# A change to a kernel

A Trainium2 kernel in raw Bass. Each change is traced through the code before it is run; then its result is given, and at the end why.

## The inputs

From the reference program:

~~~python
D_MODEL = 1024
BATCH = 1
SEQ = 128
DEPTH = 2
DEC_BATCH = 1
DEC_SEQ = 128
PAST_LEN = 128
GRID_W = 64
MA_HEADS = 4
MA_DK = 128
MA_DV = 128
MA_CHUNK = 64
NA_HEADS = 8
NA_DH = 64
NA_KR_MAX = 8
NA_KC = 16
NA_QB = 16
NA_KB = NA_QB + NA_KC
CTX_QBLOCK = 128
HG_HEADS = 4
HG_DK = 128
HG_DV = 128
HG_CHUNK = 32
BRANCH_W = 512
MA_W = MA_HEADS * MA_DK
NA_W = NA_HEADS * NA_DH
HG_W = HG_HEADS * HG_DK
N_GROUPS = 4
EXP_PER_GROUP = 4
N_EXPERTS = N_GROUPS * EXP_PER_GROUP
TOP_K_INNER = 2
D_EXPERT = 512
ROPE_BASE = 10000.0
LN_EPS = 1e-5
RMS_EPS = 1e-6
DEEPNORM_ALPHA = (2 * DEPTH) ** 0.25
DEEPNORM_BETA = (8 * DEPTH) ** -0.25
IN_SIZES = (MA_W, MA_W, MA_HEADS * MA_DV, MA_HEADS * MA_DV,
            MA_HEADS, MA_HEADS, MA_HEADS, MA_HEADS,
            NA_W, NA_W, NA_W,
            HG_W, HG_W, HG_W, HG_HEADS * HG_DV, HG_HEADS * HG_DV,
            D_MODEL, D_MODEL, D_MODEL)
N_IN = sum(IN_SIZES)
kernel_name = "hybrid_mlstm_natten_hgrn2_hmoe_diffusion_step"
~~~

The reference program's inputs, by name, type and shape:

~~~text
x_prompt: float32 [1, 128, 1024]
x_sample: float32 [1, 128, 1024]
c: float32 [1, 1024]
cache_na_k: float32 [1, 2, 8, 128, 64]
cache_na_v: float32 [1, 2, 8, 128, 64]
state_mlstm_C: float32 [1, 2, 2, 4, 128, 128]
state_mlstm_n: float32 [1, 2, 2, 4, 128]
state_mlstm_m: float32 [1, 2, 2, 4]
state_hgrn: float32 [1, 2, 2, 4, 128, 128]
c_ctx: float32 [1024]
w_mod: float32 [2, 1024, 6144]
b_mod: float32 [2, 6144]
w_in: float32 [2, 1024, 9232]
b_in: float32 [2, 9232]
mlstm_fbias: float32 [2, 2, 4]
hgrn_lb_logits: float32 [2, 2, 512]
na_rpb: float32 [2, 8, 15, 31]
w_branch: float32 [2, 3, 512, 1024]
w_out: float32 [2, 1024, 1024]
ln_g: float32 [2, 2, 1024]
ln_b: float32 [2, 2, 1024]
w_rg: float32 [2, 1024, 4]
w_re: float32 [2, 1024, 16]
w_e1: float32 [2, 16, 1024, 512]
w_e3: float32 [2, 16, 1024, 512]
w_e2: float32 [2, 16, 512, 1024]
~~~

## The kernel

This version passes the check below. Parts that the changes do not touch are left out, as marked.

~~~python
from contextlib import ExitStack
import numpy as np
import concourse.bass as bass
from concourse import mybir
F32 = mybir.dt.float32
BF16 = mybir.dt.bfloat16
U8 = mybir.dt.uint8
I32 = mybir.dt.int32
ALU = mybir.AluOpType
ACT = mybir.ActivationFunctionType
X = mybir.AxisListType.X
P = 128
D = 1024
DEPTH = 2
G = 2
KT = D // P
W = 512
# ... lines 18 to 21 left out
NE = 16
FE = 512
# ... lines 24 to 32 left out
N_MOD, N_IN, N_BR, N_OUT = 12, 18, 3, 2
MOD_SLOT = list(range(N_MOD))
IN_SLOT = [N_MOD + c for c in range(N_IN)]
FIRST_EXPERT_SLOT = N_MOD + N_IN + N_BR + N_OUT
SLOTS = FIRST_EXPERT_SLOT + 3 * NE
CAP = P // 2
# ... lines 39 to 76 left out
def stream_slot(kind, l, i):
    at = {"mod": MOD_SLOT, "in": IN_SLOT}.get(kind, list(range(N_MOD + N_IN + (N_BR if kind == "out" else 0), SLOTS)))
    return l * SLOTS + at[i]
def fields(sizes):
    at, out = 0, {}
# ... lines 82 to 90 left out
LDATA, N_LDATA = fields([("C0", 2 * W), ("S0", 2 * W), ("rpb", 2 * W), ("ck", W), ("cv", W), ("w_gates", KT * MROWS),
# ... lines 92 to 114 left out
def plan(rounds, first, needs):
    at, q = [], first
# ... lines 117 to 128 left out
FAST = list(range(13, N_IN))
# ... lines 130 to 133 left out
READ = {"C11 first": 1, "C11": 2, "C12 first": 3, "C22 first": 4, "C12 second": 5, "C22": 6, "C12": 7}
# ... lines 135 to 142 left out
def build(nc, dram, out):
    ctx = ExitStack()
    with ctx:
        def sb(name, shape, dt=F32):
            return ctx.enter_context(nc.sbuf_tensor(name, shape, dt))
        def sem(name):
            return ctx.enter_context(nc.semaphore(name))
# ... lines 150 to 166 left out
        tbuf = sb("tbuf", [P, 8 * W])
# ... lines 168 to 188 left out
        brT = tbuf[:, 0:4 * W].rearrange("p (b k t) -> p b k t", b=2, k=BT)
        em = tbuf[:, 0:2 * W].rearrange("p (d n) -> p d n", d=2)
        dg = tbuf[:, 2 * W:4 * W].rearrange("p (d n) -> p d n", d=2)
        am = tbuf[:, 4 * W:5 * W]
        qTa = tbuf[:, 5 * W:6 * W]
        kTa = tbuf[:, 6 * W:7 * W]
        hs = tbuf[:, 7 * W:8 * W]
        na_s, na_pT, na_cT, na_k_back = em, dg, am, hs
        na_o = [qTa, kTa]
        parts = tbuf[:, 0:G * P]
        chf = ch[:, :, :, :].rearrange("p g c n -> p (g c n)")
        y_part = chf[:, 0:4 * W].rearrange("p (g n) -> p g n", g=G)
        h2tok = chf[:, 4 * W:8 * W].rearrange("p (g n) -> p g n", g=G)
        xgT = tbuf[:, 0:2 * W].rearrange("p (k s) -> p k s", k=KT)
# ... lines 203 to 211 stand in the diff
        h2_rest = hbuf[:, 10 * W:12 * W]
        rank = tbuf[:, 6 * W:6 * W + G * NE].rearrange("p (g n) -> p g n", g=G)
        sent = tbuf[:, 6 * W + 32:6 * W + 32 + G * NE].rearrange("p (g n) -> p g n", g=G)
        most = tbuf[:, 6 * W + 80:6 * W + 81]
        mod_scratch = mod[:, 0, 0, 0:KT * G].rearrange("p (k g) -> p k g", k=KT)
        ahead_slot = [chf[:, 8 * W:8 * W + SLOT], chf[:, 16 * W:16 * W + SLOT]]
        early_slot = [hbuf[:, 0:SLOT], tbuf[:, 0:SLOT], chf[:, 8 * W:8 * W + SLOT], chf[:, 16 * W:16 * W + SLOT]]
        mod_half = [chf[:, 0:SLOT // 2], hbuf[:, 0:SLOT // 2]]
# ... lines 220 to 260 left out
        gw = small(G, NE)
        psum = ctx.enter_context(nc.psum_tensor("psum", [P, 8, W], F32))
# ... lines 263 to 268 left out
        Y_MOE = [(2, 3), (6, 7)]
        UP, XG, OUT = (0, 1), 4, 5
        MODS = 5
        def bank(b, n=1):
            return psum[:, b, :] if n == 1 else psum[:, b:b + n, :]
# ... lines 274 to 278 left out
        def totals(half):
            if half == 1:
                return f_T
            at = 9 * W + 2 * (W - 2 * W // half)
# ... lines 283 to 297 left out
        ident = c_("ident")
# ... lines 299 to 324 left out
        slot_used = sem("slot_used")
# ... lines 326 to 381 left out
        pick_ready = sem("pick_ready")
        gathered = sem("gathered")
        xg_ready = sem("xg_ready")
        up_exp = sem("up_exp")
        hid_ready = sem("hid_ready")
        hid_turned = sem("hid_turned")
        hidT_ready = sem("hidT_ready")
        sel_ready = sem("sel_ready")
# ... lines 390 to 395 stand in the diff
        dve_tick, pool_tick, act_tick, pe_tick, sp_tick = (sem(f"{n}_tick") for n in ("dve", "pool", "act", "pe", "sp"))
        ticks = {nc.vector: dve_tick, nc.scalar: act_tick, nc.tensor: pe_tick, nc.sync: sp_tick}
        kv_stored = sem("kv_stored")
        state_stored = sem("state_stored")
        hgrn_stored = sem("hgrn_stored")
        y_stored = sem("y_stored")
        N_STATE = 4 * 16
        class Chain:
            def __init__(self, eng, s, per, index=0):
                self.eng, self.s, self.per, self.index, self.n = eng, s, per, index, 0
            def __call__(self, ins, alone=None):
# ... lines 407 to 409 left out
                if alone is not None:
                    self.eng.sem_inc(alone, 1)
            def close(self):
                assert self.n <= self.per, (self.s, self.n)
                if self.n < self.per:
                    self.eng.sem_inc(self.s, self.per - self.n)
# ... lines 416 to 454 left out
        def used_e(l, p, e, j):
            return p * (3 * NE) + e * 3 + (BASE[l] + RING + FIRST_EXPERT[l] + j + 1)
        def ring_e(l, j):
            return j
        def arrived_e(l, p, e, j):
            before = LOADED[l][j] + FIRST_EXPERT[l] // RING
            if isinstance(p, int) and p == 0:
                per = 16 * EXPERT_LOADS[j] // NE
                return e * per + (before * 16 + per)
            return p * (NE * 16) + e * 16 + (before + EXPERT_LOADS[j] + 1 - NE) * 16
        def step(l, p, e):
            return l * STEPS + p * NE + (e + 1)
        def credit(eng, counts):
# ... lines 468 to 475 stand in the diff
                eng.sem_inc(s, (PASSES - 1) * NE * per)
        def fullest_expert(eng, l):
            eng.wait_ge(fullest_ready, l + 1)
            eng.sem_inc(ticks[eng], 1)
            return eng.value_load(fullest[0:1, 0:1], min_val=0, max_val=G * P)
        def further_passes(eng, n, one_pass, otherwise):
# ... lines 482 to 504 left out
        def _(sp):
            def load(l, i):
                kind, item_l, n = RING_ORDER[l][i]
                j = i % RING
                sp.wait_ge(slot_used, BASE[l] + (i + 1))
                if kind == "none":
                    sp.sem_inc(slot_loaded[j], 16)
# ... lines 512 to 527 left out
            def first_chunk(i):
                j = i % RING
                source = dram["stream"][stream_slot("in", 0, 0)]
                sp.wait_ge(slot_used, BASE[0] + (i + 1))
# ... lines 532 to 543 left out
            for l in range(DEPTH):
# ... lines 545 to 581 left out
                def expert_slot(p, e, j, used_at):
                    r = ring_e(l, j)
                    sp.wait_ge(slot_used, used_at)
                    sp.dma_start(ring[:, r, :], dram["stream"][e * 3 + (l * SLOTS + FIRST_EXPERT_SLOT + j)]).then_inc(slot_loaded[r], 16)
                def even_slot(e, j, used_at):
                    sp.wait_ge(slot_used, used_at)
# ... lines 588 to 606 left out
                def no_pass():
                    for j in range(3):
                        sp.wait_ge(slot_loaded[ring_e(l, j)], arrived_e(l, 1, -1, j))
                        sp.sem_inc(slot_loaded[ring_e(l, j)], (PASSES - 1) * 16 * NE)
                first_pass()
                if l + 1 < DEPTH:
                    for j, m in enumerate(LAYER_MODS):
                        sp.wait_ge(slot_used, used_e(l, 0, NE - 2, j))
# ... lines 615 to 625 left out
        def _(pe):
            pe.sem_inc(slot_used, RING)
# ... lines 628 to 638 left out
            def turn_x(l, sub, g, at):
                pe.wait_ge(x_ready, l * 4 + (2 * sub + g + 1))
                for b in range(2):
                    turn(at + b, x[:, g, b * W:(b + 1) * W]).then_inc(xt_filled, 1)
# ... lines 643 to 672 left out
            def mod_columns(layers, b):
                for l in layers:
                    for j in range(4):
                        at = 4 * (l - layers[0]) + j
# ... lines 677 to 679 left out
            for l in range(DEPTH):
                def h_round(n):
# ... lines 682 to 686 left out
                    if kind in ("prep", "silu", "gate"):
                        pe.sem_inc(h_pe, 1)
# ... lines 689 to 825 left out
                def product(c, p):
                    first, before = c == FAST[0], max(c - 1, FAST[0])
# ... lines 828 to 832 left out
                    if p == "S2 T2":
                        pe.wait_ge(a_summed, l + 1)
                        pe.wait_ge(b_summed, summed(l, c, "T2"))
                        pe.wait_ge(product_read, evacuated(l, c, "C11 first"))
# ... lines 837 to 841 left out
                    if p == "S3 T3":
                        pe.wait_ge(b_summed, summed(l, c, "T3"))
                        pe.wait_ge(product_read, evacuated(l, c, "C12 first"))
# ... lines 845 to 854 left out
                    mm.then_inc(slot_used if p == "S4 B22" else product_filled, 1)
                def fast_mod(c):
# ... lines 857 to 859 left out
                    mod_products(w, m, FAST_MODS, True, True).then_inc(slot_used, 1)
                for q in ([0, 2, 1, 3] if l == 0 else [0, 1, 2, 3]) + list(range(4, QUARTERS)):
# ... lines 862 to 898 left out
                    if part:
                        mm.then_inc(slot_used if g else proj_filled, 1)
                    if q % 4 == 3 and c in MODS_AFTER[l]:
# ... lines 902 to 904 left out
                        mod_products(w, m, MODS, True, True).then_inc(slot_used, 1)
                pe.wait_ge(br_ready, l * 3 + 2)
                turn_branch(2)
                for b in range(N_BR):
# ... lines 909 to 913 left out
                    for g in range(G):
                        if (b, g) == (0, 1):
                            pe.wait_ge(proj_read, proj(l, N_IN - 1, 1))
                        for hf in range(2):
                            if b:
                                pe.wait_ge(br_added, l * 12 + (4 * (b - 1) + 2 * g + hf + 1))
# ... lines 920 to 922 left out
                            mm.then_inc(slot_used if (g, hf) == (1, 1) else br_filled, 1)
# ... lines 924 to 928 left out
                def out_proj(g, hf):
# ... lines 930 to 933 left out
                    mm.then_inc(slot_used if g else out_filled, 1)
# ... lines 935 to 974 left out
                pe.matmul(psum[:, T, NE:2 * NE], rest[1], sent[:, 1, :], start=False, stop=True).then_inc(ranked, 1)
                pe.matmul(psum[:, T + 1, 0:NE], ones, sent[:, 0, :], start=True, stop=False)
                pe.matmul(psum[:, T + 1, 0:NE], ones, sent[:, 1, :], start=False, stop=True).then_inc(totalled, 1)
                pe.wait_ge(h2_ready, l * 4 + 4)
                w_down = ring[:, ring_e(l, 2), :].rearrange("p (k n) -> p k n", k=BT)
                halves_of = [slice(0, CAP), slice(CAP, P)]
                def gather_split(n, part, at, first=False):
                    pe.wait_ge(pick_ready, n + 2)
                    pe.wait_ge(xg_ready, n + part if at == XG else n)
                    if first:
                        pe.wait_ge(h2_split, l * G + G)
                    for j in range(4):
                        for g in range(G):
                            for s in range(3):
                                mm = pe.matmul(psum[:, at, j * P:(j + 1) * P], h2_parts[:, s, g, (4 * part + j) * P:(4 * part + j + 1) * P],
                                               e_pick_b[:, g, :], start=((g, s) == (0, 0)), stop=((g, s) == (G - 1, 2)))
                    mm.then_inc(gathered, 1)
                def gather(n, part, at):
                    pe.wait_ge(pick_ready, n + 2)
                    pe.wait_ge(xg_ready, n + part if at == XG else n)
                    for j in range(4):
                        for g in range(G):
                            mm = pe.matmul(psum[:, at, j * P:(j + 1) * P], h2tok[:, g, (4 * part + j) * P:(4 * part + j + 1) * P],
                                           e_pick[:, g, :], start=(g == 0), stop=(g == G - 1))
                    mm.then_inc(gathered, 1)
                def up(j, p, e, i, ahead=False, rest=None):
                    if ahead:
                        pe.wait_ge(ahead_loaded[j], e * 8 + (l * (NE // 2 * 16) + 16))
                        w_up = ahead_slot[j].rearrange("p (k n) -> p k n", k=KT)
                    else:
                        pe.wait_ge(slot_loaded[ring_e(l, j)], arrived_e(l, p, e + i, j))
                        w_up = ring[:, ring_e(l, j), :].rearrange("p (k n) -> p k n", k=KT)
                    for k in range(KT):
                        if rest is not None and k == KT // 2:
                            pe.wait_ge(xg_ready, rest)
                        for hf in range(2):
# ... lines 1011 to 1019 stand in the diff
                        n = step(l, p, e + i)
                        up(1, p, e, i, ahead=i == 0 and isinstance(p, int))
# ... lines 1022 to 1040 stand in the diff
                        pe.wait_ge(selT_ready, n + 1)
                        pe.wait_ge(slot_loaded[ring_e(l, 2)], arrived_e(l, p, e + i, 2))
                        for k in range(BT):
                            for hf in range(2):
                                mm = pe.matmul(psum[halves_of[hf], OUT, :], ehidT[:, (k % 2) * P + (k // 2) * CAP:(k % 2) * P + (k // 2) * CAP + CAP],
                                               w_down[:, k, hf * W:(hf + 1) * W], start=(k == 0), stop=(k == BT - 1))
                        mm.then_inc(slot_used, 1)
                        if i == 0:
                            up(0, p, e, 1)
# ... lines 1050 to 1062 stand in the diff
                    up(0, p, 0, 0, ahead=isinstance(p, int), rest=n + 2)
                    pair(p, 0, first=True)
                    with pe.Fori(2, NE - 3, 2) as e:
                        pair(p, e)
                    n_fullest = fullest_expert(pe, l) if isinstance(p, int) else None
                    pair(p, NE - 2, last=True)
                    return n_fullest
                def no_pass():
                    pe.wait_ge(slot_used, used_e(l, 1, 0, -1))
                    pe.sem_inc(slot_used, (PASSES - 1) * 3 * NE)
# ... lines 1073 to 1077 left out
        def _(act):
            credit(act, ACT_STEP)
# ... lines 1080 to 1082 left out
            def modulate(l, sub, g, at, both=1):
                act.wait_ge(mod_ready, l + sub + 1)
                act.wait_ge(xt_filled, l * 8 + (4 * sub + 2 * g + 2))
                for j in range(4):
                    scale, shift = (mod[:, l, j, r:r + 1] for r in (mod_row(SCALE[sub], 1, g), mod_row(SHIFT[sub], 1, g)))
                    ins = act.activation(hT[:, 4 + j, g * P:(g + 1) * P], psum[:, at + 1, j * P:(j + 1) * P], ACT.Identity,
                                         scale=scale, bias=shift)
                ins.then_inc(xt_read_act, both)
            for l in range(DEPTH):
# ... lines 1092 to 1094 left out
                def h_round(n):
                    kind, g, i = H_ROUNDS[n]
                    act.wait_ge(h_pe, l * NH + (n + 1))
                    if kind == "prep":
# ... lines 1099 to 1104 left out
                        act.sem_inc(h_act, 1)
                    elif kind == "silu":
                        act.wait_ge(h_forget, l * G + (g + 1))
                        act.activation(qk[:, K_F::3, :], f_T, ACT.Copy, scale=-1.0, bias=1.0).then_inc(h_act, 1)
                    elif kind == "level":
                        if i < NL:
                            if i:
                                act.wait_ge(h_widened, (l * G + g) * (2 * NL - 2) + 2 * i)
                            act.activation(k_x.rearrange("p (m s n) -> p m s n", s=2, n=1 << i), crossing(K_F, K_B, 1 << i, slice(0, W)),
                                           ACT.Copy).then_inc(h_act, 1)
                        else:
                            act.sem_inc(h_act, 1)
                    elif kind == "keys":
                        act.activation(k_tok, bank(EX, 2), ACT.Copy).then_inc(h_act, 1)
# ... lines 1119 to 1133 left out
                def t_round(n):
                    kind, g, i = T_ROUNDS[n]
                    act.wait_ge(t_pe, l * NT + (n + 1))
                    if kind == "gates":
                        act.activation(parts, psum[:, T, 0:G * P], ACT.Copy).then_inc(t_act, 1)
# ... lines 1139 to 1154 left out
                    elif kind == "turn":
                        act.activation(kTa, bank(T + 1), ACT.Copy, scale=QSCALE).then_inc(t_act, 1)
                    elif kind == "state":
# ... lines 1158 to 1160 left out
                        act.sem_inc(t_act, 1)
                    elif kind == "norm_state":
# ... lines 1163 to 1167 left out
                        act.sem_inc(t_act, 1)
# ... lines 1169 to 1176 left out
                    elif kind == "na_back":
# ... lines 1178 to 1180 left out
                        act.sem_inc(t_act, 1)
                    elif kind == "na_cache":
                        act.activation(na_cT, bank(T), ACT.Copy).then_inc(t_act, 1)
# ... lines 1184 to 1193 left out
                    elif kind == "na_probs" and g == 1:
                        act.activation(na_pT[:, 1, :], bank(T + 1), ACT.Copy).then_inc(t_act, 1)
                    else:
                        act.sem_inc(t_act, 1)
# ... lines 1198 to 1201 left out
                def branch_out(b):
                    act.wait_ge(br_turned, l * 3 + (b + 1))
                    if b == 2:
                        act.wait_ge(slot_used, used(l, AT[l]["branch", l, 0]))
                    act.activation(tbuf[:, (b % 2) * 1024:(b % 2) * 1024 + 1024].rearrange("p (b n) -> p b n", b=2),
                                   bank(TURNED[b], 2), ACT.Copy).then_inc(br_ready, 1)
# ... lines 1208 to 1239 left out
                act.sem_inc(gates_ready, 1)
                act.wait_ge(kv_stored, l * 32 + 32)
                branch_out(2)
                for g in range(G):
                    for b in range(2):
                        act.wait_ge(yt_filled, l * 4 + (2 * g + b + 1))
                        act.activation(hT[:, 4 * b:4 * b + 4, g * P:(g + 1) * P],
                                       bank(4 + 2 * g + b).rearrange("p (k n) -> p k n", k=4), ACT.Copy).then_inc(yt_ready, 1)
# ... lines 1248 to 1251 left out
                def tokens_back(g):
                    for b in range(2):
                        act.wait_ge(h2_turned, l * 4 + (2 * g + b + 1))
                        act.activation(h2tok[:, g, b * W:(b + 1) * W], bank(2 * b + g), ACT.Copy).then_inc(h2_ready, 1)
# ... lines 1256 to 1264 left out
                def middle(g):
                    act.wait_ge(h2_left, l * G + (g + 1))
                    act.activation(h2_parts[:, 1, g, :], h2_rest, ACT.Copy).then_inc(h2_middle, 1)
                def sigmoid_exp(n, p, e):
                    act.wait_ge(slot_used, used_e(l, p, e, 0))
                    act.wait_ge(hid_ready, n)
                    act.activation(esig, psum[:, UP[0], 0:FE // 2], ACT.Exp, scale=-1.0).then_inc(up_exp, 1)
                def pair(p, e, first=False, last=False):
                    for i in range(2):
                        n = step(l, p, e + i)
# ... lines 1275 to 1291 stand in the diff
                    act.wait_ge(spread, step(l, p, 0) * 4)
                    if isinstance(p, int):
                        act.wait_ge(h2_ready, l * 4 + 4)
                        act.wait_ge(x_ready, l * 4 + 4)
                        act.activation(h2_parts[:, 0, :, :], h2tok, ACT.Copy).then_inc(h2_high, 1)
                    sigmoid_exp(step(l, p, 0), p, 0)
                    pair(p, 0, first=True)
                    with act.Fori(2, NE - 3, 2) as e:
                        pair(p, e)
                    n_fullest = fullest_expert(act, l) if isinstance(p, int) else None
                    pair(p, NE - 2, last=True)
                    return n_fullest
                def no_pass():
                    skip(act, l, ACT_STEP)
                further_passes(act, expert_pass(0), expert_pass, no_pass)
                for g in range(G):
                    norm_scale(1, g)
                    if l + 1 < DEPTH:
                        modulate(l + 1, 0, g, 2 + 2 * g)
                        if g == 0:
                            act.wait_ge(layer_mods_filled, 1)
                            act.activation(sig, bank(1), ACT.Copy).then_inc(layer_mods_copied, 1)
                link.close()
        @block.vector
        def _(dve):
            tt, ts, stt = dve.tensor_tensor, dve.tensor_scalar, dve.scalar_tensor_tensor
            dve.sem_inc(ldata_free, 1)
            dve.sem_inc(x_ready, G)
            dve.sem_inc(proj_read, 2 * RING)
# ... lines 1321 to 1326 left out
            ts(mod_scratch, mod_scratch, 1.0, None, ALU.add).then_inc(dve_tick, 1)
# ... lines 1328 to 1331 left out
            for l in range(DEPTH):
# ... lines 1333 to 1367 left out
                def h_round(n):
                    kind, g, i = H_ROUNDS[n]
                    dve.wait_ge(h_pe, l * NH + (n + 1))
                    if kind == "prep":
                        dve.wait_ge(h_exp, l * (3 * G) + (2 * g + 1))
                        ts(hsig, hsig, 1.0, LN_MAX, ALU.add, ALU.min).then_inc(h_plus, 1)
                        dve.sem_inc(h_dve, 1)
# ... lines 1375 to 1383 left out
                    elif kind == "level":
                        if i == 0:
                            tt(heads(att), heads(bank(PP)), over_heads(ident), ALU.mult).then_inc(h_dve, 1)
# ... lines 1387 to 1391 left out
                    elif kind == "keys":
                        dve.sem_inc(h_dve, 1)
                    elif kind == "out":
# ... lines 1395 to 1397 left out
                        ts(h4, h4, 1.0 / DK, RMS_EPS, ALU.mult, ALU.add).then_inc(h_square, 1)
                        dve.wait_ge(h_act, l * NH + (n + 1))
                        tt(heads(o_norm[:, g, :]), heads(o_sb), over_cols(h4b), ALU.mult).then_inc(h_dve, 1)
                    elif kind == "gate":
                        s = hbuf[:, 0:W]
                        dve.wait_ge(h_exp, l * (3 * G) + (2 * G + g + 1))
                        ts(s, s, 1.0, LN_MAX, ALU.add, ALU.min).then_inc(h_plus, 1)
# ... lines 1405 to 1407 left out
                def t_round(n):
                    kind, g, i = T_ROUNDS[n]
                    dve.wait_ge(t_pe, l * NT + (n + 1))
                    if kind == "forget":
# ... lines 1412 to 1421 left out
                        ts(fn, fn, 1.0, None, ALU.add).then_inc(t_half, 1)
                        link(ts(fz, fz, 0.0, None, ALU.min))
                        dve.wait_ge(t_act, l * NT + (n + 1))
                        tt(lf, fz, fn, ALU.subtract).then_inc(t_dve, 1)
                    elif kind == "cumsum":
                        flat = [v.rearrange("p d g h -> p (d g h)") for v in (bc, ig)]
                        link(dve.tensor_copy(flat[0], psum[:, T, 0:16]))
                        tt(flat[1], flat[1], flat[0], ALU.subtract).then_inc(t_dve, 1)
# ... lines 1430 to 1434 left out
                    elif kind == "decay":
                        for d in range(2):
                            ins = tt(heads(em[:, d, :]), over_heads(mask[1 - d]), heads(bank(T + d)), ALU.subtract)
                            if g == 0:
                                last = (P - 1) * (1 - d)
# ... lines 1440 to 1442 left out
                        dve.sem_inc(t_dve, 1)
# ... lines 1444 to 1479 left out
                    elif kind == "gate":
                        dve.wait_ge(t_back, l * 3 + (g + 2))
                        ts(am, am, 1.0, LN_MAX, ALU.add, ALU.min).then_inc(t_half, 1)
                        dve.wait_ge(t_act, l * NT + (n + 1))
                        tt(ch[:, g, AO, :], am, hs, ALU.mult).then_inc(t_dve, 1)
                    elif kind == "na_scores":
                        s = heads(na_s[:, 0, :])
                        if g == 0:
                            link(dve.tensor_reduce(n_mx, heads(bank(T)), X, ALU.max))
                            ts(n_mb, n_mx, -NSCALE, None, ALU.mult).then_inc(t_half, 1)
                        else:
# ... lines 1491 to 1494 left out
                            ts(n_mb, n_mx, -1.0, None, ALU.mult).then_inc(t_half, 1)
                        dve.sem_inc(t_dve, 1)
# ... lines 1497 to 1505 left out
                    else:
                        dve.sem_inc(t_dve, 1)
                def a_sums():
# ... lines 1509 to 1512 left out
                    tt(a_sum["S4"], a_block("A12"), a_sum["S2"], ALU.subtract).then_inc(a_summed, 1)
                def first_sums(c):
                    chunk_arrived(dve, l, c)
                    block = lambda name: b_block(l, c, name)
                    tt(b_sum["T1"], block("B12"), block("B11"), ALU.subtract).then_inc(b_summed, 1)
                    dve.wait_ge(b_summed, summed(l, c, "T1"))
                    tt(b_sum["T2"], block("B22"), b_sum["T1"], ALU.subtract).then_inc(b_summed, 1)
                def fast_part(c, part):
# ... lines 1521 to 1526 left out
                    if part == 0:
# ... lines 1528 to 1530 left out
                        tt(b_sum["T3"], block("B22"), block("B12"), ALU.subtract).then_inc(b_summed, 1)
# ... lines 1532 to 1534 left out
                    if part == 1:
# ... lines 1536 to 1538 left out
                        tt(b_sum["T4"], block("B21"), b_sum["T2"], ALU.subtract).then_inc(b_summed, 1)
# ... lines 1540 to 1543 left out
                    if part == 2:
# ... lines 1545 to 1548 left out
                        dve.wait_ge(slot_used, used(l, AT[l]["in", l, c]))
                        tt(out(1, 2), out(1, 2), p_("S4 B22"), ALU.add).then_inc(product_read, 1)
                    if part == 3:
                        if c in MODS_AFTER[l]:
                            lm, m = MODS_AFTER[l][c]
                            dve.wait_ge(slot_used, used(l, AT[l]["mod", lm, m]))
# ... lines 1555 to 1557 left out
                        dve.sem_inc(proj_read, 1)
# ... lines 1559 to 1562 left out
                for q in range(QUARTERS):
# ... lines 1564 to 1584 left out
                    elif q % 2:
                        if g:
                            dve.wait_ge(slot_used, used(l, AT[l]["in", l, c]))
# ... lines 1588 to 1600 left out
                        if g and c in MODS_AFTER[l]:
                            lm, m = MODS_AFTER[l][c]
                            dve.wait_ge(slot_used, used(l, AT[l]["mod", lm, m]))
# ... lines 1604 to 1614 left out
                for b in range(3):
                    for g in range(G):
                        for hf in range(2):
                            n = 2 * g + hf
                            if n == 3:
                                dve.wait_ge(slot_used, used(l, AT[l]["branch", l, b]))
# ... lines 1621 to 1624 left out
                            if b == 0:
                                tt(yh, bank(BR_BANK[g] + hf), gate, ALU.mult).then_inc(br_added, 1)
# ... lines 1627 to 1630 left out
                def residual(sub, g, hf):
                    if sub == 0:
                        if g:
                            dve.wait_ge(slot_used, used(l, AT[l]["out", l, hf]))
                        else:
                            dve.wait_ge(out_filled, l * 2 + (hf + 1))
                        src = bank(2 * hf + g)
                    else:
                        dve.wait_ge(spread, (l * PASSES + 1) * (NE * 4) + (2 * g + hf + 1))
# ... lines 1640 to 1647 left out
                def normalise(sub, g):
                    link(dve.bn_aggr(bn2[:, g, :], bn6[:, g, :, :].rearrange("p a b -> p (a b)")))
                    ts(rstd[:, g, :], bn2[:, g, 1:2], LN_EPS, None, ALU.add).then_inc(ln_var, 1)
# ... lines 1651 to 1672 left out
                tt(r_d, lg[:, :, 0:4], r_mx.unsqueeze(2).to_broadcast([P, G, 4]), ALU.subtract).then_inc(rt_half, 1)
                link(tt(r_x, lg[:, :, 4:20].rearrange("p g (a b) -> p g a b", a=4), r_sel.unsqueeze(3).to_broadcast([P, G, 4, 4]), ALU.mult))
                link(dve.tensor_reduce(r_le, r_x.rearrange("p g a b -> p g b a"), X, ALU.add))
# ... lines 1676 to 1681 left out
                tt(r_e, r_m2, r_m1, ALU.subtract).then_inc(rt_half, 1)
# ... lines 1683 to 1688 left out
                sums = psum[:, T, 0:G * NE].rearrange("p (a n) -> p a n", a=G)
                link(stt(out=rank, in0=sums[:, 0:G, :], scalar=1.0, in1=sent, op0=ALU.add, op1=ALU.mult))
                def weights():
                    dve.wait_ge(rt_exp, l * 2 + 1)
                    link(dve.tensor_reduce(r_p, r_d, X, ALU.add))
                    link(dve.reciprocal(r_p, r_p))
                    dve.wait_ge(rt_exp, l * 2 + 2)
                    link(ts(r_w, r_e, 1.0, None, ALU.add))
                    link(dve.reciprocal(r_w, r_w))
                    link(tt(r_w, r_w, r_p, ALU.mult))
                    link(tt(r_e, r_e, r_w, ALU.mult))
                    link(tt(r_o1, r_o1, r_w.unsqueeze(2).to_broadcast([P, G, 4]), ALU.mult))
                    link(tt(r_o2, r_o2, r_e.unsqueeze(2).to_broadcast([P, G, 4]), ALU.mult))
# ... lines 1702 to 1707 stand in the diff
                    ts(fullest[:, :], most, 0.0, None, ALU.add).then_inc(fullest_ready, 1)
                def split_tokens(g):
                    dve.wait_ge(h2_high, l + 1)
                    dve.wait_ge(h2_split, l * G + g)
                    tt(h2_rest, h2tok[:, g, :], h2_parts[:, 0, g, :], ALU.subtract).then_inc(h2_left, 1)
                    dve.wait_ge(h2_left, l * G + (g + 1))
                    dve.wait_ge(h2_middle, l * G + (g + 1))
                    tt(h2_parts[:, 2, g, :], h2_rest, h2_parts[:, 1, g, :], ALU.subtract).then_inc(h2_split, 1)
                def pick_pair(n, e, out=e_pick):
                    dve.wait_ge(gathered, n)
                    for i in range(2):
                        for g in range(G):
                            ins = ts(out[:, g, i * CAP:(i + 1) * CAP], c_("iota"), rank[:, g, bass.ds(e + i, 1)], None, ALU.is_equal)
# ... lines 1721 to 1730 stand in the diff
                def silu(n):
                    mlink = Chain(dve, moe_chain, 3, n)
                    dve.wait_ge(up_exp, n + 1)
                    mlink(ts(esig, esig, 1.0, None, ALU.add))
                    mlink(dve.reciprocal(esig, esig))
                    mlink(tt(esig, esig, psum[:, UP[0], 0:FE // 2], ALU.mult))
                def pair(p, e, first=False, last=False):
                    for i in range(2):
                        n = step(l, p, e + i)
                        dve.wait_ge(slot_used, used_e(l, p, e + i, 1))
                        dve.wait_ge(hid_turned, n)
                        tt(ehid, esig, psum[:, UP[1], 0:FE // 2], ALU.mult).then_inc(hid_ready, 1)
                        if i == 0:
                            select(n + 1, e + 1)
# ... lines 1745 to 1750 stand in the diff
                            if first and isinstance(p, int):
                                for g in range(G):
                                    link(ts(x[:, g, :], x[:, g, :], ALPHA, None, ALU.mult))
                        elif not last:
# ... lines 1755 to 1761 stand in the diff
                    tokens_in(n, 0, XG)
                    tokens_in(n + 1, 1, OUT)
                    if isinstance(p, int):
                        weights()
                    select(n, 0)
                    silu(n)
                    pair(p, 0, first=True)
                    dve.sem_inc(dve_tick, 1)
                    with dve.Fori(2, NE - 3, 2) as e:
                        pair(p, e)
                    n_fullest = fullest_expert(dve, l) if isinstance(p, int) else None
                    pair(p, NE - 2, last=True)
                    return n_fullest
                def next_pass(p):
                    dve.wait_ge(ln_loaded, l * 64 + 64)
                    dve.wait_ge(spread, step(l, p, 0) * 4)
                    parts = [(g, slice(hf * W, (hf + 1) * W), bank(Y_MOE[g][hf])) for g in range(G) for hf in range(2)]
                    for i, (g, cols, src) in enumerate(parts):
                        tt(y_part[:, g, cols], src, gate_b[1][:, 2 * (i % 2) + g, :], ALU.mult)
                    ts(rank, rank, -float(CAP), None, ALU.add).then_inc(rank_moved, 1)
# ... lines 1782 to 1785 left out
                    dve.wait_ge(spread, step(l, p, NE) * 4)
                    dve.sem_inc(dve_tick, 1)
                def no_pass():
                    dve.sem_inc(rank_moved, PASSES - 1)
# ... lines 1790 to 1802 left out
        def _(pool):
            tt = pool.tensor_tensor
            pool.wait_ge(const_loaded, 16)
            for l in range(DEPTH):
                link = Chain(pool, pool_chain, 64, l)
                pool.wait_ge(ldata_loaded, l * 16 + 16)
                def h_round(n):
# ... lines 1810 to 1824 left out
                    else:
                        pool.sem_inc(h_pool, 1)
                def t_round(n):
                    kind, g, i = T_ROUNDS[n]
                    pool.wait_ge(t_pe, l * NT + (n + 1))
                    if kind == "max":
                        pool.wait_ge(t_dve, l * NT + (n + 1))
                        tt(mt[:, :, g, :], bc[:, :, g, :], mx[:, :, g, :], ALU.add)
                        tt(wi[:, :, g, :], m0[:, :, g, :], mx[:, :, g, :], ALU.subtract).then_inc(t_pool, 1)
                    elif kind == "read_b" and g == 0:
                        pool.sem_inc(pool_tick, 1)
# ... lines 1836 to 1839 left out
                    else:
                        pool.sem_inc(t_pool, 1)
# ... lines 1842 to 1856 left out
                def sigmoid_plus(c, g):
                    pool.wait_ge(sig_exp, l * 12 + ((c - 12) * 2 + g + 1))
                    pool.sem_inc(pool_tick, 1)
# ... lines 1860 to 1920 left out
def kernel(**inputs):
# ... lines 1922 to 1935 left out
    for l in range(DEPTH):
# ... lines 1937 to 1950 left out
        def put(name, a):
            at, n = LDATA[name]
# ... lines 1953 to 2000 left out
~~~

## The check

Each version is built for the chip and then run in the instruction-level simulator with its race detector on. The run must end, and the outputs must be finite and agree with the reference within bounds. A version can fail by a data race, a semaphore race, a deadlock, NaN or inf, wrong values, a read of memory that it has not written, or a refusal by the build. The simulator fills memory that was never written with NaN and refuses most reads of bytes that still belong to an earlier tile.

## Change 1, to the kernel above

~~~diff
--- before.py
+++ after.py
@@ -203,9 +203,16 @@
         esig = tbuf[:, 2 * W:2 * W + FE // 2]
         ehid = tbuf[:, 2 * W + FE // 2:3 * W]
         ehidT = tbuf[:, 3 * W:3 * W + FE // 2]
-        e_sel = tbuf[:, 3 * W + FE // 2:4 * W].rearrange("p (g n) -> p g n", g=G)
+        e_sel = tbuf[:, 3 * W + FE // 2:3 * W + FE // 2 + G * P // 2].bitcast(BF16).rearrange("p (g n) -> p g n", g=G)
         e_out = tbuf[:, 4 * W:5 * W]
-        e_selT = [tbuf[:, at:at + G * P].rearrange("p (g n) -> p g n", g=G) for at in (5 * W, 7 * W)]
+        e_selT = [tbuf[:, at:at + G * P // 2].bitcast(BF16).rearrange("p (g n) -> p g n", g=G) for at in (5 * W, 7 * W)]
+        e_selT_last = tbuf[:, 7 * W:7 * W + G * P].rearrange("p (g n) -> p g n", g=G)
+        e_parts = chf[:, 0:3 * W // 2].bitcast(BF16).rearrange("p (s n) -> p s n", s=3)
+        ident_b = tbuf[:, 6 * W + 96:6 * W + 96 + P // 2].bitcast(BF16)
+        gw_parts = tbuf[:, 6 * W + 160:6 * W + 160 + 2 * G * NE].bitcast(BF16).rearrange("p (g n s) -> p g n s", g=G, s=4)
+        gw_rest = tbuf[:, 6 * W + 224:6 * W + 224 + G * NE].rearrange("p (g n) -> p g n", g=G)
+        e_weight = tbuf[:, 6 * W + 256:6 * W + 256 + 2 * G].bitcast(BF16).rearrange("p (g s) -> p g s", g=G)
+        slot_weight = tbuf[:, 6 * W + 264:6 * W + 265]
         e_pick = tbuf[:, 5 * W + G * P:5 * W + 2 * G * P].rearrange("p (g n) -> p g n", g=G)
         e_pick_b = tbuf[:, 7 * W + G * P:7 * W + G * P + G * P // 2].bitcast(BF16).rearrange("p (g n) -> p g n", g=G)
         h2_parts = hbuf[:, 4 * W:10 * W].bitcast(BF16).rearrange("p (s g n) -> p s g n", s=3, g=G)
@@ -390,6 +397,9 @@
         sel_turned = sem("sel_turned")
         selT_ready = sem("selT_ready")
         eout_ready = sem("eout_ready")
+        slot_weight_read = sem("slot_weight_read")
+        out_read = sem("out_read")
+        out_high, out_left, out_middle = sem("out_high"), sem("out_left"), sem("out_middle")
         spread = sem("spread")
         dve_chain, pool_chain, act_chain = sem("dve_chain"), sem("pool_chain"), sem("act_chain")
         moe_chain = sem("moe_chain")
@@ -468,8 +478,9 @@
             for s, per in counts:
                 eng.sem_inc(s, per)
         PE_STEP = ((gathered, 1), (sel_turned, 1), (hid_turned, 1), (spread, 4))
-        ACT_STEP = ((up_exp, 1), (selT_ready, 1), (hidT_ready, 1), (eout_ready, 1))
-        DVE_STEP = ((pick_ready, 1), (sel_ready, 1), (xg_ready, 1), (hid_ready, 1), (moe_chain, 3))
+        ACT_STEP = ((up_exp, 1), (selT_ready, 1), (hidT_ready, 1), (out_high, 1), (out_middle, 1))
+        DVE_STEP = ((pick_ready, 1), (sel_ready, 1), (xg_ready, 1), (hid_ready, 1), (moe_chain, 3),
+                    (slot_weight_read, 1), (out_read, 1), (out_left, 1), (eout_ready, 1))
         def skip(eng, l, counts):
             for s, per in counts:
                 eng.wait_ge(s, (l * PASSES + 1) * (NE * per) + per)
@@ -1011,9 +1022,15 @@
                             mm = pe.matmul(psum[halves_of[hf], UP[j], 0:FE // 2], xgT[:, k, halves_of[i]], w_up[:, k, hf * (FE // 2):(hf + 1) * (FE // 2)],
                                            start=(k == 0), stop=(k == KT - 1))
                     mm.then_inc(slot_used, 1)
-                def spread_group(n, i, g, opens=False, closes=False):
+                def spread_group(i, g, opens=False):
+                    for s in range(3):
+                        for hf in range(2):
+                            mm = pe.matmul(bank(Y_MOE[g][hf]), e_selT[i][halves_of[hf], g, :], e_parts[halves_of[hf], s, :], start=opens and s == 0, stop=False)
+                            if s == 2:
+                                mm.then_inc(spread, 1)
+                def spread_last(g):
                     for hf in range(2):
-                        pe.matmul(bank(Y_MOE[g][hf]), e_selT[i][halves_of[hf], g, :], e_out[halves_of[hf], :], start=opens, stop=closes)\
+                        pe.matmul(bank(Y_MOE[g][hf]), e_selT_last[halves_of[hf], g, :], e_out[halves_of[hf], :], start=False, stop=True)\
                           .then_inc(spread, 1)
                 def pair(p, e, first=False, last=False):
                     for i in range(2):
@@ -1022,19 +1039,22 @@
                         if i == 1 and not last:
                             gather_split(n + 1, 0, XG, first=first and isinstance(p, int))
                         pe.wait_ge(sel_ready, n + 1)
-                        pe.wait_ge(eout_ready, n)
+                        pe.wait_ge(out_read, n)
                         for g in range(G):
-                            mm = pe.transpose(psum[:, OUT, g * P:(g + 1) * P], e_sel[:, g, :], ident)
+                            pe.matmul(psum[:, OUT, g * P:(g + 1) * P], e_sel[:, g, :], ident_b, start=True, stop=True)
+                        for g in range(G):
+                            mm = pe.matmul(psum[:, UP[1], FE // 2:FE // 2 + 3], e_sel[:, g, :], e_weight[:, g, 0:3], start=(g == 0), stop=(g == G - 1))
                         mm.then_inc(sel_turned, 1)
-                        if i == 0 and not first:
+                        if not (first and i == 0):
                             pe.wait_ge(selT_ready, n)
-                            spread_group(n - 1, 1, 0)
+                            pe.wait_ge(eout_ready, n)
+                            spread_group(1 - i, 0, opens=first)
                         pe.wait_ge(hid_ready, n + 1)
                         for j in range(2):
                             mm = pe.transpose(psum[:, UP[0], j * P:(j + 1) * P], ehid[:, j * P:(j + 1) * P], ident)
                         mm.then_inc(hid_turned, 1)
-                        if i == 0 and not first:
-                            spread_group(n - 1, 1, 1)
+                        if not (first and i == 0):
+                            spread_group(1 - i, 1, opens=first)
                         if i == 1 and not last:
                             gather_split(n + 1, 1, XG)
                         pe.wait_ge(hidT_ready, n + 1)
@@ -1050,13 +1070,13 @@
                         elif not last:
                             pe.wait_ge(xg_ready, n + 3)
                             up(0, p, e + 2, 0, ahead=isinstance(p, int))
-                        if i == 0 or last:
-                            pe.wait_ge(eout_ready, n + 1)
+                        else:
+                            pe.wait_ge(out_read, n + 1)
                             for g in range(G):
-                                spread_group(n, i, g, opens=first and i == 0, closes=last and i == 1)
+                                spread_last(g)
                 def expert_pass(p):
                     n = step(l, p, 0)
-                    pe.wait_ge(eout_ready, n)
+                    pe.wait_ge(out_read, n)
                     gather(n, 0, XG)
                     gather(n, 1, OUT)
                     pe.wait_ge(xg_ready, n + 1)
@@ -1275,17 +1295,22 @@
                         act.wait_ge(sel_turned, n + 1)
                         if not (first and i == 0):
                             act.wait_ge(spread, (n - 1) * 4)
-                        act.activation(e_selT[i].rearrange("p g n -> p (g n)"), psum[:, OUT, 0:G * P], ACT.Copy).then_inc(selT_ready, 1)
+                        turned = e_selT_last if last and i == 1 else e_selT[i]
+                        act.activation(turned.rearrange("p g n -> p (g n)"), psum[:, OUT, 0:G * P], ACT.Copy).then_inc(selT_ready, 1)
                         act.wait_ge(hid_turned, n + 1)
                         act.activation(ehidT, psum[:, UP[0], 0:FE // 2], ACT.Copy).then_inc(hidT_ready, 1)
                         split_here = first and i == 0 and isinstance(p, int)
                         if split_here:
                             middle(0)
-                        act.wait_ge(slot_used, used_e(l, p, e + i, 2))
-                        act.wait_ge(spread, n * 4)
-                        act.activation(e_out, bank(OUT), ACT.Copy).then_inc(eout_ready, 1)
-                        if split_here:
                             middle(1)
+                        if last and i == 1:
+                            act.sem_inc(out_high, 1)
+                            act.sem_inc(out_middle, 1)
+                        else:
+                            act.wait_ge(out_read, n + 1)
+                            act.activation(e_parts[:, 0, :], e_out, ACT.Copy).then_inc(out_high, 1)
+                            act.wait_ge(out_left, n + 1)
+                            act.activation(e_parts[:, 1, :], e_out, ACT.Copy).then_inc(out_middle, 1)
                         if not (last and i == 1):
                             sigmoid_exp(n + 1, p, e + i + 1)
                 def expert_pass(p):
@@ -1702,6 +1727,11 @@
                     link(tt(r_in, r_o1, r_o2, ALU.add))
                     link(tt(gw.rearrange("p g (a b) -> p g a b", a=4), r_sel.unsqueeze(3).to_broadcast([P, G, 4, 4]),
                             r_in.unsqueeze(2).to_broadcast([P, G, 4, 4]), ALU.mult))
+                    dve.tensor_copy(ident_b, ident)
+                    link(dve.tensor_copy(gw_parts[:, :, :, 0], gw))
+                    link(tt(gw_rest, gw, gw_parts[:, :, :, 0], ALU.subtract))
+                    link(dve.tensor_copy(gw_parts[:, :, :, 1], gw_rest))
+                    link(tt(gw_parts[:, :, :, 2], gw_rest, gw_parts[:, :, :, 1], ALU.subtract))
                     dve.sem_inc(ldata_free, 1)
                     dve.wait_ge(totalled, l + 1)
                     link(dve.tensor_reduce(most, psum[:, T + 1, 0:NE], X, ALU.max))
@@ -1721,10 +1751,27 @@
                         ins.then_inc(pick_ready, 1)
                 def select(n, e):
                     dve.wait_ge(sel_turned, n)
+                    dve.tensor_copy(e_weight, gw_parts[:, :, bass.ds(e, 1), :].rearrange("p g a s -> p g (a s)"))
                     for g in range(G):
                         ins = ts(e_sel[:, g, :].rearrange("p (a n) -> p a n", a=2), c_("iota").unsqueeze(1).to_broadcast([P, 2, CAP]),
-                                 rank[:, g, bass.ds(e, 1)], gw[:, g, bass.ds(e, 1)], ALU.is_equal, ALU.mult)
+                                 rank[:, g, bass.ds(e, 1)], None, ALU.is_equal)
                     ins.then_inc(sel_ready, 1)
+                def weighted_rows(n, p, e, whole=False):
+                    dve.wait_ge(sel_turned, n + 1)
+                    dve.tensor_reduce(slot_weight, psum[:, UP[1], FE // 2:FE // 2 + 3], X, ALU.add).then_inc(slot_weight_read, 1)
+                    dve.wait_ge(slot_weight_read, n + 1)
+                    dve.wait_ge(slot_used, used_e(l, p, e, 2))
+                    dve.wait_ge(spread, n * 4)
+                    ts(e_out, bank(OUT), slot_weight, None, ALU.mult).then_inc(out_read, 1)
+                    if whole:
+                        dve.sem_inc(out_left, 1)
+                        dve.sem_inc(eout_ready, 1)
+                        return
+                    dve.wait_ge(out_high, n + 1)
+                    tt(e_out, e_out, e_parts[:, 0, :], ALU.subtract).then_inc(out_left, 1)
+                    dve.wait_ge(out_left, n + 1)
+                    dve.wait_ge(out_middle, n + 1)
+                    tt(e_parts[:, 2, :], e_out, e_parts[:, 1, :], ALU.subtract).then_inc(eout_ready, 1)
                 def tokens_in(n, part, at):
                     dve.wait_ge(gathered, n + 1)
                     dve.tensor_copy(xgT[:, 4 * part:4 * part + 4, :], bank(at).rearrange("p (k s) -> p k s", k=4)).then_inc(xg_ready, 1)
@@ -1745,6 +1792,7 @@
                             if first and isinstance(p, int):
                                 for g in range(G):
                                     split_tokens(g)
+                            weighted_rows(n, p, e)
                             silu(n + 1)
                             if not last:
                                 pick_pair(n + 2, e + 2, e_pick_b)
@@ -1755,7 +1803,10 @@
                             tokens_in(n + 1, 0, XG)
                             select(n + 1, e + 2)
                             tokens_in(n + 2, 1, XG)
+                            weighted_rows(n, p, e + 1)
                             silu(n + 1)
+                        else:
+                            weighted_rows(n, p, e + 1, whole=True)
                 def expert_pass(p):
                     n = step(l, p, 0)
                     pick_pair(n, 0)
~~~

### Trace

1. Inventory, in diff order.
 - Views: `e_sel`, `e_selT` and `ident_b` become bf16. `e_selT_last` is fp32 at tbuf 7W. `e_parts` takes chf 0:768. `gw_parts`, `gw_rest`, `e_weight` and `slot_weight` take tbuf 6W+160 to 6W+265.
 - Semaphores: `slot_weight_read`, `out_read`, `out_high`, `out_left`, `out_middle`.
 - Step tables: `eout_ready` moves from ACT to DVE.
 - PE: `spread_group` uses three bf16 parts, `spread_last` is fp32. Selection is turned by matmul into OUT (bank 5). Weights go to `psum[:, UP[1], 256:259]` (bank 1). Spreads move one step later.
 - ACT: writes `e_parts` 0 and 1.
 - DVE: splits `gw`, fills `e_weight`, and `weighted_rows` drains OUT.

2. Space inside tbuf. `rank` ends at 6W+32, `sent` at +64, `most` at +81. `ident_b` is 96..160, `gw_parts` 160..224 (64 words, 128 bf16 = 2*16*4), `gw_rest` 224..256, `e_weight` 256..260, `slot_weight` 264. All are disjoint. `e_selT[1]` is 7W..7W+128 and `e_selT_last` 7W..7W+256, while `e_pick_b` starts at 7W+256. They touch but do not overlap.

3. Does anyone write column 3 of `gw_parts`? No split line does, yet `dve.tensor_copy(e_weight, gw_parts[...])` copies it. Those bytes lie in `kTa` (6W:7W), filled by `act.activation(kTa, bank(T + 1), ...)` earlier in the layer. Column 3 is the high half of a finite fp32 word, and PE reads only `e_weight[:, g, 0:3]`. Neither unwritten memory nor a NaN comes from this.

4. `e_parts` over `y_part`. `next_pass` writes `y_part` before its expert pass; where it is read stands in lines 1782 to 1785, which are left out. In pass 0 `y_part` is not in use. `h2tok` starts at 4W = 2048, past 768. The use of `mod_half` on chf 0:2048 is also left out.

5. Counts. Credits start each semaphore at one step's worth, so expert 0 has n = 1. `spread`: two g times two hf increments at s == 2 give 4 per step, and `spread_last` also gives 4. Step 1's spread finishes at 8. ACT writes `e_selT[i]` for n after `spread >= (n-1)*4`, which means step n-2 is spread, the earlier user of that buffer. The overlay `e_selT_last` uses the same wait. Both hold.

6. Deadlock on the first trip? DVE n=1: `ehid` (hid_ready 2), `select(2, 1)` after `sel_turned >= 2`, `split_tokens`, then `weighted_rows` needs `slot_used` for the down product and `spread >= 4` (credit). PE reaches the down product through `hidT_ready 2` and `selT_ready 2`, both from ACT. ACT runs `middle(0)`, `middle(1)` before `out_read >= 2`, matching DVE's order. At n=2 (i=1), PE needs `eout_ready >= 2`, made by DVE after `out_middle 2`. DVE waits `spread >= 8` only after its `ehid`, so PE gets `hid_ready 3` and finishes the second `spread_group`. The middle trip n=8 has the same shape. Last, n=16: PE waits `out_read 17`, then `spread_last`. No cycle is found.

7. `e_out` and `e_parts` hazards. ACT reads `e_out` after `out_read n+1`. DVE overwrites it after `out_high n+1`, ACT reads again after `out_left n+1`, and DVE takes part 2 after both. The overwrite of `e_parts` follows `out_read n+1`, itself behind `spread >= n*4`, when PE has read step n-1's parts. These bytes are ordered.

8. Arithmetic. `e_sel` holds 0 and 1 in bf16, so its turn against `ident_b` is exact. The three-way split of `gw` and of the weighted rows keeps close to fp32 precision. Slots 0..63 repeat on partitions 64..127, so `slot_weight` fits both halves of `bank(OUT)`. The K=64 row halves write different banks (`Y_MOE[g][hf]`), as the Trainium skill's "PSUM — Partial Sum Buffer" asks of row tiles. Values look right.

9. Legality. The weight product writes three fp32 columns with bf16 operands, legal. `ts(e_out, bank(OUT), slot_weight, ...)` has one PSUM tensor and one pointer scalar, legal. `link` is used four more times; DVE's `per` is in a left-out line, so the assert in `close` cannot be evaluated.

10. Who else uses bank 1 when the weight product writes it? PE order for n=1: `up(1, ...)` increments `slot_used`, `pe.wait_ge(sel_ready, 2)`, `pe.wait_ge(out_read, 1)`, two matmuls to OUT, then two into `psum[:, UP[1], 256:259]`. `sel_ready 2` came from `select(n, 0)` before `silu`, and `out_read 1` is a credit. Neither involves the `ehid` read. DVE meanwhile waits `slot_used` for j=1 and `hid_turned >= 1` (credit), and runs `tt(ehid, esig, psum[:, UP[1], 0:FE // 2], ALU.mult)`. PE waits `hid_ready >= 2` only after the weight product. So a TensorE write and a VectorE read of bank 1, on all four quadrants, have no order between them.

11. Does disjoint column range save it? The same PSUM page says that disjoint columns of one bank and quadrant still collide, and that synchronisation must be by bank and quadrant. Columns 0:256 against 256:259 therefore do not close it. In time they can meet too: both start once `up(1)` ends, the DVE read covers 256 elements and PE puts only two short matmuls in front.

12. Is the second reader of the bank ordered? `dve.tensor_reduce(slot_weight, psum[:, UP[1], 256:259], ...)` increments `slot_weight_read`, for which no printed PE line waits. After i=0, PE does the down product, `up(0, p, e, 1)`, then `up(1)` for n=2, writing bank 1 again. At n=1 DVE is still behind `split_tokens(0)` and `split_tokens(1)`. Only the next weight product is held, by `out_read`. This is a second unordered pair on the bank. Exact bytes stay safe: the next write of 256:259 follows `out_read n+1`, and `up(1)` over 0:256 follows `hid_ready n+1`.

13. Does the earlier version share UP[1] this way? There bank 1 was written only by `up(1)` and read only for `ehid`, fenced by `slot_used` and `hid_ready`. The conflict is new.

14. Weighing. Deadlock, values and unwritten reads found no fault in the printed lines. The bank-1 overlap occurs at the first expert step and recurs on every one, ahead of any output comparison. The forecast is a PSUM bank conflict between the PE weight product and the DVE `ehid` read. The remaining doubt is whether the detector counts by bank or only by bytes, since by bytes everything traced is ordered.

Verdict before the run: it fails with a data race (chance of passing: 35 in 100).

### Result

The version failed with a data race.

~~~text
PsumBankConflict: PSUM bank conflict (core 0): DVE READ(psum) and the earlier PE WRITE(psum) both use PSUM bank 1, partitions 0-31, and nothing orders them: the earlier instruction is PE instruction #1119 and engine DVE is only synchronized with PE instructions through #1115.
Prior Instruction I-2184 :  PE Matmult out=[dt.float32@psum_set+768:[[4096, 128], [1, 3]]] in=[dt.bfloat16@tbuf_set+6660:[[8192, 128], [1, 3]], dt.bfloat16@tbuf_set+3712:[[8192, 128], [1, 128]]] start_tensor_calc=False stop_tensor_calc=True tile_size=(128, 128) tile_position=(0, 0)  update:S[sel_turned]++1
Current Instruction I-8135 : DVE TensorTensor wait:S[hid_turned]>=1 out=[dt.float32@tbuf_set+1280:[[4096, 128], [1, 256]]] in=[dt.float32@tbuf_set+1024:[[4096, 128], [1, 256]], dt.float32@psum_set+512:[[4096, 128], [1, 256]]] op=AluOpType.mult  update:S[hid_ready]++1
~~~

## Trying a fix

Steps 10 and 12 found it: PE #1119 is the bank 1 weight product, while DVE's `ehid` multiply is synchronised only through #1115. The product must wait for that read through `hid_ready`, and the next `up(1)` for `slot_weight_read`.

~~~diff
--- before.py
+++ after.py
@@ -1036,4 +1036,5 @@
                     for i in range(2):
                         n = step(l, p, e + i)
+                        pe.wait_ge(slot_weight_read, n)
                         up(1, p, e, i, ahead=i == 0 and isinstance(p, int))
                         if i == 1 and not last:
@@ -1043,4 +1044,5 @@
                         for g in range(G):
                             pe.matmul(psum[:, OUT, g * P:(g + 1) * P], e_sel[:, g, :], ident_b, start=True, stop=True)
+                        pe.wait_ge(hid_ready, n + 1)
                         for g in range(G):
                             mm = pe.matmul(psum[:, UP[1], FE // 2:FE // 2 + 3], e_sel[:, g, :], e_weight[:, g, 0:3], start=(g == 0), stop=(g == G - 1))
~~~

Both DVE reads of bank 1 now precede the PE write that follows them. DVE raises `hid_ready` before it waits for the step's `sel_turned`, and `slot_weight_read` needs no later PE work, so neither wait closes a cycle. The credit of one covers the first `up(1)`. A second fault hidden by the first, likely in the `chf` overlay or left-out lines, is the main remaining risk; a pass is more likely than not. Chance of passing: 76 in 100.

The patched version passed the check.

The run confirms that the two waits together pass; neither was tested alone, and the patched version was not run on a chip. The patch cures the fault by ordering both pairs on bank 1. It gives up an overlap: `sel_turned` and the first `spread_group` now come after the `ehid` read. The product could instead stand below the older `hid_ready` wait, now redundant, if `sel_turned` were split.

## Why change 1 failed

The deciding rule is in the Trainium skill's "PSUM — Partial Sum Buffer": accesses of two engines to one bank × quadrant must be ordered, even in disjoint columns. Before change 1 no weight product stood between `up(1)` and the `ehid` read, and `slot_used` ordered that read. A chip would be harmed when the accesses meet: the page reports `PSUM_COLLISION` and wrong data for colliding readers. Whether they meet in time was not run.

The trace in hindsight. The forecast was right. Steps 10 and 11 decided it. Step 13 is false in "bank 1 was written only by `up(1)` and read only for `ehid`": `tokens_back` reads `bank(2 * b + g)`, bank 1 at b = 0, g = 1, and ACT copies `bank(1)` into `sig`. The words hold only among the printed expert-step lines. Step 1 is too broad in "Spreads move one step later": the second expert of each pair but the last was already spread in the next step, and the last expert of a pass is still spread in its own step, so only the first expert of each pair moved. The doubt in step 14 is settled: the detector counts by bank. The second pair, in step 12, was not reported; the patched version orders it too, but no run shows whether the check would have refused it. Steps 4 and 9 left doubts on unprinted lines; the failing version got through the build, so the `link` count of step 9 did not stop it, and the patched version passed with the overlay of step 4 unchanged. Step 6 only asserted its middle trip.

To carry over. When a change puts a small PE result in spare columns of a PSUM bank, list every other engine's access to that bank in the quadrants that the result touches, and find the wait that orders each one, because disjoint columns do not separate them.
